# A change to a kernel

A Trainium2 kernel in raw Bass. Each change is traced through the code before it is run; then its result is given, and at the end why.

## The inputs

From the reference program:

~~~python
D_MODEL = 1024
BATCH = 1
SEQ = 512
DEPTH = 2
CHUNK = 64
EPS = 1e-6
HEAD_DIM = 64
ATTN_WIDTH = D_MODEL // 2
ATTN_HEADS = ATTN_WIDTH // HEAD_DIM
ROPE_DIM = HEAD_DIM // 4
ROPE_THETA = 500000.0
IDX_HEADS = 4
IDX_DIM = 64
IDX_SCALE = (IDX_DIM ** -0.5) * (IDX_HEADS ** -0.5)
TOPK_MAX = 256
QBLOCK = 64
CONV_WIDTH = D_MODEL // 2
CONV_GROUPS = 8
CONV_K = 3
N_BRANCH = 2
MLP_HIDDEN = 4 * D_MODEL
PROJ_SIZES = (ATTN_WIDTH, ATTN_WIDTH, ATTN_WIDTH, IDX_HEADS * IDX_DIM, IDX_DIM, IDX_HEADS,
              CONV_WIDTH, CONV_WIDTH, CONV_WIDTH, N_BRANCH * D_MODEL)
IN_COLS = sum(PROJ_SIZES)
DEPTH_2 = 1
ATTN_WIDTH_2 = D_MODEL // 2
ATTN_HEAD_DIM = 64
N_ATTN_HEADS = ATTN_WIDTH_2 // ATTN_HEAD_DIM
MLSTM_WIDTH = D_MODEL - ATTN_WIDTH_2
N_MLSTM_HEADS = 4
MLSTM_HEAD_DIM = MLSTM_WIDTH // N_MLSTM_HEADS
MLSTM_CHUNK = 64
CONV_WIDTH_2 = 4
DILATED_PATTERNS = ((128, 1), (512, 4), (2048, 16))
ATTN_BLOCK = 128
ATTN_SCALE = ATTN_HEAD_DIM ** -0.5
N_MOD = 6
def setup_inputs(seed=0):
    out = dict(first_inputs(seed))
    for name, value in second_inputs(seed + 1).items():
        if name != "x":
            out[name + "_2"] = value
    return out
def setup_inputs(seed=0):
    import zlib
    import numpy as np
    out = dict(_drawn_inputs(seed))
    spreads = {}
    factors = {'g_mix_2': 5.21,
     'b_conv_2': 64.0,
     'b_igate_2': 64.0,
     'q_norm_g_2': 8.0,
     'k_norm_g_2': 8.0,
     'mlstm_norm_g_2': 22.047,
     'g_ffn_2': 11.193}
    for name, (base, spread) in spreads.items():
        noise = np.random.default_rng([zlib.crc32(name.encode()), seed]).standard_normal(out[name].shape)
        drawn = base * np.exp(spread * noise) if base else spread * noise
        out[name] = __import__('jax').numpy.asarray(drawn.astype(out[name].dtype))
    for name, factor in factors.items():
        out[name] = (out[name] * factor).astype(out[name].dtype)
    return out
~~~

## The kernel

This version passes the check below. Parts that the changes do not touch are left out, as marked.

~~~python
import numpy as np
from contextlib import ExitStack
import concourse.bass as bass
from concourse import mybir
F32 = mybir.dt.float32
F32R = mybir.dt.float32r
ALU = mybir.AluOpType
ACT = mybir.ActivationFunctionType
AX_X = mybir.AxisListType.X
P = 128
S = 512
D = 1024
KT = D // P
LAYERS = 2
HEADS, HD = 8, 64
# ... lines 16 to 23 left out
FF_TILES = [8, 8, 6]
# ... lines 25 to 33 left out
C_QA, C_KA, C_VA, C_IF, C_QM, C_KM, C_VM, C_OG, C_OUT, C_FF = 0, 2, 4, 6, 7, 9, 11, 13, 15, 19
HEAD2_SLOTS = [t for t in range(2 * C_IF, 2 * C_OUT) if t != 2 * C_IF + 1]
F_ROW, LOW_ROW = 32, 64
IF_ROWS = LOW_ROW + F_ROW + MH
# ... lines 38 to 43 left out
def feed_forward():
    plan, j, hid = [], C_FF, 0
    for nt in FF_TILES:
        for b in range(nt + 4):
            kind = "down" if b >= nt else "up" if b % 2 else "gate"
            plan.append((j + b, kind, hid, b, nt))
        j, hid = j + nt + 4, hid + nt
# ... lines 51 to 67 stand in the diff
    for t, b in enumerate(SECOND_BANKS):
        j = C_FF + (t - T_FF) // 2
        if t >= T_FF and j in FAST:
# ... lines 71 to 78 left out
BANK_USES, FAST_USES = bank_uses()
# ... lines 80 to 83 left out
TRI = [0, 128, 384, 768, 1280]
TRT = [0, 512, 896, 1152, 1280]
ROPE_SLOT = [0, 1, 2, 4, 5, 6, 7, 8, 9, 10, 11]
ROPE_GROUPS = ((0, 3), (3, 7), (7, 11))
ROTARY = HD // 4
# ... lines 89 to 112 left out
    before = first_tile(B_MLP) // 4
# ... lines 114 to 117 left out
def two_blocks(nc, weights, ada, c_rows, consts, rope, tri_bias, mult_bias, tri_mask, layer_params, params, x_in, selectors, out):
    with ExitStack() as ctx:
        def sb(name, shape, dt=F32, scope=ctx):
            return scope.enter_context(nc.sbuf_tensor(name, shape, dt))
        sb("front", [P, (ROW - FIRST_FREE % ROW) // 4])
        x = sb("x", [P, KT, S])
        a_hi = sb("a_hi", [P, KT, S], F32R)
        a_lo = sb("a_lo", [P, KT, S], F32R)
# ... lines 126 to 156 left out
        late_raw = sb("late_raw", [P, HK * HS], F32, twelve)
# ... lines 158 to 168 left out
        b_hi = sb("b_hi", [P, KT, S], F32R, two)
        b_lo = sb("b_lo", [P, KT, S], F32R, two)
        two.close()
# ... lines 172 to 178 stand in the diff
        yc_all = sb("yc", [P, KT * S + 2 * TT * MH], F32, four)
        four.close()
        five = ExitStack()
        ws = sb("ws", [P, 2, 2, HK * P], F32R, five)
        sums_ff = sb("sums", [P, 7, HS], F32, five)
        p1_ff = sb("p1_copy", [P, HS], F32, five)
# ... lines 185 to 187 left out
        xs2_m = sb("xs2_m", [P, 2, HK, HS], F32R, ten)
        ws1_m = sb("ws1_m", [P, 2, HK * P], F32R, ten)
# ... lines 190 to 211 left out
        def sem(name):
            return ctx.enter_context(nc.semaphore(name))
# ... lines 214 to 222 left out
        w_hi_ready = sem("w_hi_ready")
# ... lines 224 to 270 left out
        h_hi = sem("h_hi")
# ... lines 272 to 336 left out
        t_hi = sem("t_hi")
        t_split = sem("t_split")
        raw_copied = sem("raw_copied")
# ... lines 340 to 345 stand in the diff
        s_split = sem("s_split")
        s1_split = sem("s1_split")
        late_hi = sem("late_hi")
# ... lines 349 to 353 left out
        def wcols(t, slot, deep, kt, c0, n):
            return t[:, slot, :].rearrange("p (k c) -> p k c", k=deep)[:, kt, c0:c0 + n]
# ... lines 356 to 383 left out
        def rotary(r, e):
            group = [r < end for _, end in ROPE_GROUPS].index(True)
            at = ROTARY * (2 * (r - ROPE_GROUPS[group][0]) + e)
# ... lines 387 to 389 left out
        def other_half(r, e, half_):
            group = rope_of(r)
            at = ROTARY * (2 * (r - ROPE_GROUPS[group][0]) + e) + half_ * ROTARY // 2
            of = HD * e + (1 - half_) * ROTARY // 2
            return rope_tiles[r][of:of + ROTARY // 2, :], rope_other[group][at:at + ROTARY // 2, :]
        def quad(w, slot, u, kh):
            return w[:, slot, :].rearrange("p (k c) -> p k c", k=KT)[:, HK * kh:HK * (kh + 1), u * P:(u + 1) * P]
        def in_bank(b):
            return ps[b][:, :].rearrange("p (k c) -> p k c", k=HK)
        def by_depth(t):
            return t.rearrange("p (k c) -> p k c", k=HK)
        MLP, FF = 0, 1
        sum_parts = [[[by_depth(t[:, e, :]) for e in range(2)] for t in place]
                     for place in ((ws1_m, ws2_m, ws4_m), (ws[:, 0, :, :], ws[:, 1, :, :], ws4))]
        x_sums = [[[t[:, e, :, :] for e in range(2)] for t in place] for place in ((xs[1], xs[2], xs2_m), xs[0:3])]
# ... lines 405 to 411 stand in the diff
            [*(xs_raw[:, i, 1, :] for i in range(3)), late_raw[:, :]])]
        s1_raw = [by_depth(bias[:, P:P + HK * P]), by_depth(bias[:, 0:HK * P])]
        g_flat = g[:, 0:4, :].rearrange("p a b -> p (a b)")
        sums = [g_flat[:, 0:7 * HS].rearrange("p (a b) -> p a b", a=7), sums_ff[:, :, :]]
        p1_copy = [g_flat[:, 7 * HS:8 * HS], p1_ff[:, :]]
        result = [[t[:, 2 * u:2 * u + 2, :].rearrange("p a b -> p (a b)") for u in range(2)] for t in sums]
        first_sq = [ps[b][:, :] for b in (3, 4, 5, 7)] * 2
        def f32(ap):
            return ap.bitcast(F32)
        @block.sync
        def _(sync):
# ... lines 423 to 447 left out
            for n in range(2, BLOCKS):
                sync.wait_ge(w_lo_ready, 4 * (n - 1))
                if n - 2 in FAST_BLOCKS:
                    sync.wait_ge(s_sum, 4 * FAST_BLOCKS.index(n - 2) + 8)
# ... lines 452 to 461 left out
        def _(pool):
# ... lines 463 to 470 left out
            def split(n, s):
                pool.wait_ge(w_hi_ready, n - 1)
                for e in range(4):
                    low_piece(s, e)
            def split_gates(n, s):
                pool.wait_ge(w_hi_ready, n - 1)
                raw, hi = (m[:, s, :].rearrange("p (k c) -> p k c", k=KT)[:, :, LOW_ROW:IF_ROWS] for m in (w_raw, w_hi))
                nc.gpsimd.tensor_tensor(hi, raw, f32(hi), ALU.subtract).then_inc(w_lo_ready, 4)
# ... lines 479 to 481 left out
            def split_fast(n, k_):
                s = n % 2
                pool.wait_ge(w_hi_ready, n - 1)
# ... lines 485 to 488 left out
                hi, lo = sum_parts[site][0]
                nc.gpsimd.tensor_tensor(lo, s1_raw[site], f32(hi), ALU.subtract).then_inc(s1_split, 1)
# ... lines 491 to 493 left out
            def x_sum_low(l, i):
                hi, lo = x_sums[MLP][i]
                pool.wait_ge(t_hi, nth(l, 4, T_ORDER.index(i)))
                nc.gpsimd.tensor_tensor(lo, x_sums_f32[MLP][i], f32(hi), ALU.subtract).then_inc(t_split, 1)
# ... lines 498 to 520 left out
        def _(pe):
# ... lines 522 to 529 left out
            def product(o, s, deep, depth, c0, m, hi, lo, low, tiles=1, between=None, at=5, slots=None):
                slots = slots or range(depth)
# ... lines 532 to 544 left out
            def tile_pair(o, s, src, ready, low, depth=KT, deep=None, slots=None):
                slots = slots or range(depth)
# ... lines 547 to 600 left out
            def scores(L, pair, part):
# ... lines 602 to 605 left out
                for i, e in SCORE_ORDER[part]:
                    rows = slice(HD * e, HD * e + HD)
# ... lines 608 to 629 left out
            def beside(L, s):
# ... lines 631 to 637 left out
                if LOGIT_SLOT <= s < LOGIT_SLOT + IDX_HEADS:
# ... lines 639 to 643 left out
                    for i, e in LOGIT_ORDER[part]:
                        rows = slice(HD * e, HD * e + HD)
# ... lines 646 to 662 left out
            def fast_block(L, site, k_, j, uses, src=(a_hi, a_lo), moving=None, depth=HK, moving_ready=None):
                s = j % 2
                b11, b21, b22 = ([m[:, HK * kh:HK * (kh + 1), HS * th:HS * (th + 1)] for m in src]
                                 for kh, th in ((0, 0), (1, 0), (1, 1)))
                def raw(u, kh):
                    return [quad(w, s, u, kh) for w in (w_hi, w_lo)]
                def part(o, form, moving):
                    (fh, fl), (mh, ml) = form, moving
                    for kt in range(depth):
                        nc.tensor.matmul(o, fh[:, kt, :], mh[:, kt, :], start=kt == 0, stop=False)
                        nc.tensor.matmul(o, fh[:, kt, :], ml[:, kt, :], start=False, stop=False)
                        last = nc.tensor.matmul(o, fl[:, kt, :], mh[:, kt, :], start=False, stop=kt == depth - 1)
                    return last
                def low_ready(i):
                    pe.wait_ge(w_lo_ready, nth(L, 4 * LAYER_BLOCKS, 4 * j + i))
                def free(b):
                    pe.wait_ge(bank_free[b], nth(L, LAYER_BANKS, uses[b]))
                def x_sum_ready(i):
                    if k_ == 0:
                        pe.wait_ge(t_split, nth(L, 4, T_ORDER.index(i)))
                left, right = slice(0, HS), slice(HS, S)
                forms, moving, moving_ready = sum_parts[site], moving or x_sums[site], moving_ready or x_sum_ready
                free(0)
                low_ready(0)
                part(ps[0][:, left], raw(0, 0), b11).then_inc(part_done, 1)
                free(1)
                low_ready(1)
                part(ps[1][:, left], raw(0, 1), b21).then_inc(part_done, 1)
                pe.wait_ge(s_split, fast_nth(L, k_, 2, 1))
                moving_ready(1)
                part(ps[1][:, right], forms[1], moving[1]).then_inc(part_done, 1)
                free(2)
                pe.wait_ge(s1_split, fast_nth(L, k_, 1, 2))
                moving_ready(0)
                part(ps[2][:, left], forms[0], moving[0]).then_inc(part_done, 1)
                low_ready(2)
                moving_ready(2)
                part(ps[2][:, right], raw(1, 0), moving[2]).then_inc(part_done, 1)
                free(3)
                pe.wait_ge(s_split, fast_nth(L, k_, 2, 2))
                part(ps[3][:, left], forms[2], b22).then_inc(part_done, 1)
# ... lines 704 to 709 stand in the diff
            with pe.Fori(0, LAYERS) as L:
                for j in range(B_MLP):
                    s, t = j % 2, first_tile(j)
                    low = low_parts(L, 4 * j)
                    if j == B_IK:
                        tile(L, t, s, KT, 0, a_hi, a_lo, low, m=HD + IDX_HEADS, tiles=2,
                             between=lambda: sum_squares(L, 0), at=7)
# ... lines 717 to 998 left out
            tile_pair([ps[n][:, :] for n in range(4)], (C_OUT + 2) % 2, (a_hi, a_lo),
                      lambda kt: pe.wait_ge(m_split, kt + 1), lows[2], depth=AT)
            for n in range(4):
                t = T_OUT + KT + 4 + n
                pe.wait_ge(bank_free[n], nth(L, LAYER_BANKS, BANK_USES[t]))
                product(ps[n][:, :], (C_OUT + 3) % 2, AT, AT, n * P, P, lambda kt: a_hi[:, kt, :], lambda kt: a_lo[:, kt, :],
# ... lines 1005 to 1011 stand in the diff
                    if j in FAST:
                        fast_block(L, FF, FAST.index(j), j, FAST_USES[j])
                        j += 1
# ... lines 1015 to 1019 left out
                    if j == C_FF + 1:
                        for u in range(2):
                            pe.wait_ge(bank_free[2 + u], nth(L, LAYER_BANKS, BANK_USES[t + u]))
                        tile_pair((ps[2][:, :], ps[3][:, :]), j % 2, (a_hi, a_lo), normed_ready(1), low)
                        j += 1
                        continue
                    for u in range(2):
                        tile(L, SECOND_BANKS[t + u], j % 2, KT, u * P, a_hi, a_lo, low, uses=BANK_USES[t + u])
                    j += 1
                for b in range(4):
                    t = T_FF + 2 * (j - C_FF)
                    low = low_parts(L, 4 * j)
                    if b == 0:
                        for u in range(2):
                            pe.wait_ge(bank_free[SECOND_BANKS[t + u]], nth(L, LAYER_BANKS, BANK_USES[t + u]))
                        tile_pair([ps[SECOND_BANKS[t + u]][:, :] for u in range(2)], j % 2, (b_hi, b_lo),
                                  lambda kt: pe.wait_ge(h_split, nth(L, 8 * CHUNKS, hid + kt)), low, depth=nt, deep=KT,
                                  slots=slots)
# ... lines 1038 to 1045 stand in the diff
                        tile(L, SECOND_BANKS[t + u], j % 2, KT, u * P, b_hi, b_lo, low, depth=nt, uses=BANK_USES[t + u],
                             slots=slots)
                    j += 1
                hid += nt
        @block.scalar
        def _(act):
            def w_split(L, n, at=0):
                act.wait_ge(w_loaded[n % 2], nth(L, LAYER_BLOCKS // 2, at * 4 + n // 2, 16))
                nc.scalar.activation(w_hi[:, n % 2, :], w_raw[:, n % 2, :], ACT.Copy).then_inc(w_hi_ready, 1)
            def x_parts(n, gain, square_first=False):
                if square_first:
                    nc.scalar.activation(g[:, n % 2, :], x[:, n, :], ACT.Square).then_inc(x_sq, 1)
                nc.scalar.activation(a_hi[:, n, :], x[:, n, :], ACT.Copy, scale=gain).then_inc(x_hi, 1)
# ... lines 1059 to 1082 left out
            def pair_out(L, pair):
                act.wait_ge(pair_done, nth(L, AT, pair))
                nc.scalar.activation(q[:, pair, :], ps[7][:, :], ACT.Copy).then_inc(pair_copied, 1)
            def y_high(L, i):
                act.wait_ge(pair_copied, nth(L, AT, i))
                nc.scalar.activation(y_hi[:, i, :], q[:, i, :], ACT.Copy).then_inc(y_hi_ready, 1)
            act.dma_start(sp[:, :], params).then_inc(params_loaded, 16)
            def first_piece(s, e):
                piece = slice(e * BLK // 4, (e + 1) * BLK // 4)
                nc.scalar.activation(w_hi[:, s, piece], w_raw[:, s, piece], ACT.Copy).then_inc(first_hi, 1)
# ... lines 1093 to 1115 left out
            def beside(L, s, t):
                b = t % 4
                if s < 2:
                    nc.scalar.activation(iq[:, s, :], ps[b][:, :], ACT.Copy).then_inc(bank_free[b], 1)
# ... lines 1120 to 1131 left out
                if 2 * B_CONV <= s < 2 * B_G1 and (s - 2 * B_CONV) % 6 >= 4:
                    i = 2 * ((s - 2 * B_CONV) // 6) + s % 2
                    act.wait_ge(cy_ready, nth(L, AT, i))
                    nc.scalar.activation(y_hi[:, i, :], g[:, 6 + s % 2, :], ACT.Copy).then_inc(cy_hi, 1)
# ... lines 1136 to 1154 left out
            def raw_copies(L, k_, f):
# ... lines 1156 to 1158 left out
                nc.scalar.activation(in_bank(5), quad(w_raw, f % 2, 0, 0), ACT.Copy).then_inc(raw_copied, 1)
            def column_high(f, u):
                raw, hi = (m[:, f % 2, :].rearrange("p (k c) -> p k c", k=KT)[:, :, u * P:(u + 1) * P] for m in (w_raw, w_hi))
                return nc.scalar.activation(hi, raw, ACT.Copy)
            def p1_copy_out(L, site, k_):
                act.wait_ge(part_done, fast_nth(L, k_, 6, 7))
                act.wait_ge(p1_used, fast_nth(L, k_, 1, 1))
                nc.scalar.activation(p1_copy[site], ps[0][:, 0:HS], ACT.Copy).then_inc(p1_copied, 1)
# ... lines 1167 to 1172 left out
            def late_parts(L, site, k_, f):
                act.wait_ge(s_sum, fast_nth(L, k_, 4, 6))
                column_high(f, 1).then_inc(late_hi, 1)
# ... lines 1176 to 1182 left out
            for L in range(LAYERS):
                for j in range(B_MLP):
                    t0, t1 = first_tile(j), first_tile(j + 1)
# ... lines 1186 to 1199 left out
                    if j == B_V + 1:
# ... lines 1201 to 1203 left out
                        act.wait_ge(tile_done, nth(L, LAYER_TILES, t1 - 1))
# ... lines 1205 to 1209 left out
                    for t in range(t0, t1):
# ... lines 1211 to 1218 left out
                        elif j < B_MIX:
                            n = t - first_tile(B_YATT)
                            act.wait_ge(merged_ready, nth(L, KT, n))
                            nc.scalar.activation(b_hi[:, n, :], g[:, n, :], ACT.Copy, scale=0.5).then_inc(merged_hi, 1)
# ... lines 1223 to 1232 left out
                def h_high(c, m):
                    act.wait_ge(h_ready, nth(L, 8 * CHUNKS, c * 8 + m))
                    nc.scalar.activation(b_hi[:, m, :], g[:, 6 + m % 2, :], ACT.Copy).then_inc(h_hi, 1)
# ... lines 1236 to 1239 left out
                def near_far(n):
                    if n == 0:
                        act.wait_ge(rms_ready, nth(L, 2, 1))
                    if n >= 2:
                        act.wait_ge(t_used, nth(L, HK, n - 2))
                    nc.scalar.activation(g[:, n % 2, :], x[:, n, :], ACT.Copy, scale=lp[:, LP_GMLP + n:LP_GMLP + n + 1])
                    nc.scalar.activation(ps[4 + n % 2][:, :], x[:, HK + n, :], ACT.Copy,
                                         scale=lp[:, LP_GMLP + HK + n:LP_GMLP + HK + n + 1]).then_inc(t_near, 1)
                def fast_ups(c):
                    at = B_MLP + 8 * c
                    for b in range(UP):
                        k_ = UP * (c - 1) + b
                        if b + 1 < UP:
                            column_high(at + b + 1, 0).then_inc(w_hi_ready, 1)
# ... lines 1254 to 1269 left out
                        for u in range(2):
# ... lines 1271 to 1274 left out
                            nc.scalar.activation(b_hi[:, m, :], result[MLP][u], ACT.Square).then_inc(h_hi, 1)
# ... lines 1276 to 1298 left out
                def downs(c):
                    last, then = c == CHUNKS - 1, B_MLP + 8 * c + 8
                    for n in range(8, 16):
# ... lines 1302 to 1307 left out
                        if not last and n == 13:
                            column_high(then, 0).then_inc(w_hi_ready, 1)
# ... lines 1310 to 1330 left out
            nc.scalar.activation(shift_parts[:, :, 0], mod[:, 0:KT], ACT.Copy).then_inc(shift_hi, 1)
            act.wait_ge(ms_ready, nth(L, 1, 0))
            nc.scalar.activation(qcol[:, 1, 0:2 * TT], qcol[:, 0, 0:2 * TT], ACT.Sqrt).then_inc(root_ready, 1)
            def modulated(base, shift):
                for n in range(KT):
                    act.wait_ge(xm_ready, base + n + 1)
                    e = base // KT
                    if n == (5, 3)[e]:
                        act.wait_ge(shift_done, e + 1)
                        nc.scalar.activation(shift_row, ps[7][0:2, 0:2 * P], ACT.Copy).then_inc(shift_copied, 1)
# ... lines 1341 to 1357 left out
            for j in range(C_OUT):
                for u in range(2):
# ... lines 1360 to 1364 left out
                    elif j in (C_VA, C_VM):
                        if u:
                            act.wait_ge(v_halves, nth(L, 1, (C_VA, C_VM).index(j)))
# ... lines 1368 to 1389 left out
                    if j in (C_VA + 1, C_VM + 1):
                        first = C_VA if j < C_IF else C_VM
                        for tt in (2 * u, 2 * u + 1):
# ... lines 1393 to 1398 left out
                            nc.scalar.activation(dst, src, ACT.Copy).then_inc(bank_free[n % 4], 1)
# ... lines 1400 to 1415 left out
                    if t == 2 * C_VM + 5:
                        act.wait_ge(m_rows, 1)
                        nc.scalar.activation(row_parts[0:MH, :], row_g, ACT.Copy).then_inc(row_hi, 1)
# ... lines 1419 to 1437 left out
            def m_high(h):
                act.wait_ge(m_out, h + 1)
                nc.scalar.activation(a_hi[:, h, :], g[:, 4 + h, :], ACT.Copy, scale=mgain[:, h:h + 1]).then_inc(m_hi, 1)
# ... lines 1441 to 1454 left out
            nc.scalar.activation(y_hi[:, AT - 1, :], ps[7][:, :], ACT.Copy).then_inc(y_hi_ready, 1)
# ... lines 1456 to 1473 left out
            nc.scalar.activation(shift_parts[:, :, 0], mod[:, 3 * KT:4 * KT], ACT.Copy).then_inc(shift_hi, 1)
            for n in range(KT):
# ... lines 1476 to 1480 left out
                nc.scalar.activation(b_hi[:, n, :], x[:, n, :], ACT.Copy, scale=gs[:, KT + n:KT + n + 1]).then_inc(gate_hi, 1)
# ... lines 1482 to 1486 left out
            def next_weights(j):
                f = j + 1
                if f not in FAST:
                    w_split(L, f)
# ... lines 1491 to 1500 stand in the diff
                    first_fast(f)
                    return
                late_parts(L, FF, FAST.index(f), f)
            def first_fast(f):
                act.wait_ge(h_ready, nth(L, 8 * CHUNKS, 1))
                x_sum_high(L, FF, 1)
                evict(f - 1, 0)
                x_sum_high(L, FF, 0)
                sum_high(L, FF, 0, 1)
                evict(f - 1, 1)
                sum_high(L, FF, 0, 0)
                act.wait_ge(s_sum, fast_nth(L, 0, 4, 6))
                column_high(f, 1).then_inc(late_hi, 1)
# ... lines 1514 to 1529 stand in the diff
                elif kind == "gate":
                    n = hid + b + u
                    if n >= 2:
                        act.wait_ge(h_ready, nth(L, 8 * CHUNKS, n - 2))
                    if j in FAST:
                        act.wait_ge(results_made, FAST.index(j) + 1)
                        nc.scalar.activation(g[:, 4 + u, :], result[FF][u], ACT.Silu, scale=(1.0, -1.0)[u]).then_inc(silu_done, 1)
                    else:
                        nc.scalar.activation(g[:, 4 + u, :], ps[SECOND_BANKS[t + u]][:, :], ACT.Silu).then_inc(silu_done, 1)
                        act.drain().then_inc(bank_free[SECOND_BANKS[t + u]], 1)
# ... lines 1540 to 1548 stand in the diff
                elif j in FAST:
                    p1_copy_out(L, FF, FAST.index(j))
                if j != FAST[0] - 1:
                    for u in range(2):
                        evict(j, u)
        @block.vector
        def _(dve):
            def tt(out_, a, b_, op):
                return nc.vector.tensor_tensor(out_, a, b_, op)
# ... lines 1558 to 1609 left out
            def low_part(L, n, k_, gain):
                dve.wait_ge(x_hi, nth(L, 2 * KT, k_))
                nc.vector.scalar_tensor_tensor(a_lo[:, n, :], x[:, n, :], gain, f32(a_hi[:, n, :]), ALU.mult,
                                               ALU.subtract).then_inc(x_split, 1)
# ... lines 1614 to 1626 left out
            nc.vector.memset(f32(b_hi[:, 0, 0:2 * P]), 0.0).then_inc(warm_set, 1)
# ... lines 1628 to 1636 left out
            for n in range(KT):
# ... lines 1638 to 1640 left out
                nc.vector.scalar_tensor_tensor(a_lo[:, n, :], x[:, n, :], gain, f32(a_hi[:, n, :]), ALU.mult,
                                               ALU.subtract).then_inc(x_split, 1)
# ... lines 1643 to 1668 left out
            def y_low(L, i):
                dve.wait_ge(y_hi_ready, nth(L, AT, i))
                tt(y_lo[:, i, :], q[:, i, :], f32(y_hi[:, i, :]), ALU.subtract).then_inc(y_split, 1)
# ... lines 1672 to 1677 left out
            def convolve(L, s):
                pair, kind, e = (s - 2 * B_CONV) // 6, (s - 2 * B_CONV) % 6 // 2, s % 2
# ... lines 1680 to 1699 left out
            def beside(L, s, t):
# ... lines 1701 to 1752 left out
                if s in TOPK_SLOT:
                    rows = [bias[:, TRI[i]:TRI[i + 1]] for i in range(1, TT)]
# ... lines 1755 to 1760 left out
                    if s == TOPK_SLOT[-1]:
                        left = bias[:, TRI[1]:]
                        nc.vector.tensor_scalar(left, left, 0.5 * (TAKEN + OUTSIDE), NEG, ALU.is_gt, ALU.mult)
                        dve.drain()
                if 2 * B_CONV <= s < 2 * B_G1 and (s - 2 * B_CONV) % 6 >= 4:
                    i = 2 * ((s - 2 * B_CONV) // 6) + s % 2
                    dve.wait_ge(cy_hi, nth(L, AT, i))
                    tt(y_lo[:, i, :], g[:, 6 + s % 2, :], f32(y_hi[:, i, :]), ALU.subtract).then_inc(cy_split, 1)
# ... lines 1769 to 1795 left out
            def x_sums_low(L, site, *which):
                for i in which:
                    hi, lo = x_sums[site][i]
                    dve.wait_ge(t_hi, nth(L, 4, T_ORDER.index(i)))
                    nc.vector.scalar_tensor_tensor(lo, x_sums_f32[site][i], (1.0, -1.0)[i % 2], f32(hi), ALU.mult, ALU.subtract
                                                   ).then_inc(t_split, 1)
            def weight_sums(L, site, k_, f):
                a11, a12, a21, a22 = (quad(w_raw, f % 2, u, kh) for u in range(2) for kh in range(2))
                dve.wait_ge(raw_copied, fast_nth(L, k_, 1, 1))
                dve.wait_ge(s1_split, fast_nth(L, k_, 1, 1))
                tt(s1_raw[site], in_bank(4), a22, ALU.add).then_inc(s_sum, 1)
                tt(a21, in_bank(4), a11, ALU.add).then_inc(s_sum, 1)
                dve.drain()
                tt(in_bank(6), in_bank(5), s1_raw[site], ALU.add).then_inc(s_sum, 1)
                dve.drain()
                tt(in_bank(7), in_bank(6), a12, ALU.add).then_inc(s_sum, 1)
            def sum_low(L, site, k_, i):
                dve.wait_ge(s_hi, fast_nth(L, k_, 3, (2, 1, 3)[i]))
                hi, lo = sum_parts[site][i]
                tt(lo, in_bank((5, 6, 7)[i]), f32(hi), ALU.subtract).then_inc(s_split, 1)
# ... lines 1816 to 1823 left out
            def middle_sums(L, site, k_):
# ... lines 1825 to 1828 left out
                tt(to[:, 3, :], ps[2][:, 0:HS], to[:, 6, :], ALU.add).then_inc(bank_free[2], 1)
# ... lines 1830 to 1832 left out
            with dve.Fori(0, LAYERS) as L:
                for j in range(B_YATT):
                    t0, t1 = first_tile(j), first_tile(j + 1)
                    for u in range(2):
                        beside(L, 2 * j + u, t0 + u if t1 - t0 == 2 else t0 + 2 * u + 1)
                def merged_low(n):
                    dve.wait_ge(merged_hi, nth(L, KT, n))
                    nc.vector.scalar_tensor_tensor(b_lo[:, n, :], g[:, n, :], 0.5, f32(b_hi[:, n, :]), ALU.mult,
                                                   ALU.subtract).then_inc(merged_split, 1)
# ... lines 1842 to 1867 left out
                def chunk(c):
                    last_chunk = c == CHUNKS - 1
                    first, at = first_tile(B_MLP) + c * 16, B_MLP + 8 * c
# ... lines 1871 to 1891 left out
                    def h_low(n):
                        dve.wait_ge(h_ready, nth(L, 8 * CHUNKS, c * 8 + n))
                        dve.wait_ge(h_hi, nth(L, 8 * CHUNKS, c * 8 + n))
                        tt(b_lo[:, n, :], g[:, 6 + n % 2, :], f32(b_hi[:, n, :]), ALU.subtract).then_inc(h_split, 1)
                        dve.drain()
                    def t_forms(n):
                        t1, t2, t3, t4 = (m[:, n, :] for m in x_sums_f32[MLP])
                        near, far = g[:, n % 2, :], ps[4 + n % 2]
                        dve.wait_ge(t_near, nth(L, HK, n))
# ... lines 1901 to 1997 left out
            def modulated(base, e, shift):
                def xm_low(n):
                    dve.wait_ge(xm_hi, base + n + 1)
                    nc.vector.scalar_tensor_tensor(a_lo[:, n, :], g[:, 4 + n % 2, :], mod[:, shift + n:shift + n + 1],
                                                   f32(a_hi[:, n, :]), ALU.add, ALU.subtract).then_inc(xm_split, 1)
# ... lines 2003 to 2041 left out
            for j in range(C_OUT):
                for u in range(2):
# ... lines 2044 to 2052 left out
                    if j == C_IF:
                        dve.wait_ge(tile_done, nth(L, LAYER_TILES, t))
                        row, col, at = (row_b, SP_BF, F_ROW) if u else (row_a, SP_BI, 0)
# ... lines 2056 to 2112 left out
            tt(y_lo[:, AT - 1, :], ps[7][:, :], f32(y_hi[:, AT - 1, :]), ALU.subtract).then_inc(y_split, 1)
# ... lines 2114 to 2143 left out
            def m_low(h):
                dve.wait_ge(m_hi, h + 1)
                nc.vector.scalar_tensor_tensor(a_lo[:, h, :], g[:, 4 + h, :], mgain[:, h:h + 1], f32(a_hi[:, h, :]),
                                               ALU.mult, ALU.subtract).then_inc(m_split, 1)
# ... lines 2148 to 2191 left out
            def gate_low(n):
                dve.wait_ge(gate_hi, n + 1)
                nc.vector.scalar_tensor_tensor(b_lo[:, n, :], x[:, n, :], gs[:, KT + n:KT + n + 1], f32(b_hi[:, n, :]),
                                               ALU.mult, ALU.subtract).then_inc(gate_split, 1)
# ... lines 2196 to 2216 left out
            def x_sums_raw():
# ... lines 2218 to 2220 left out
                for n in range(HK):
                    t1, t2, t3, t4 = (m[:, n, :] for m in x_sums_f32[FF])
                    near, far = cs_rope[:, 0, :], cs_rope[:, 1, :]
# ... lines 2224 to 2227 left out
                    last = [tt(t1, near[:, 0:HS], near[:, HS:S], ALU.subtract)]
                    dve.drain()
                    last.append(nc.vector.scalar_tensor_tensor(t2, far[:, HS:S], far_shift, t1, ALU.add, ALU.add))
                    last.append(nc.vector.scalar_tensor_tensor(t3, far[:, HS:S], apart[:, n:n + 1], near[:, HS:S],
                                                               ALU.add, ALU.subtract))
                    dve.drain()
                    last.append(nc.vector.scalar_tensor_tensor(t4, far[:, 0:HS], far_shift, t2, ALU.add, ALU.subtract))
                    if n == HK - 1:
                        for done in last:
                            done.then_inc(t_raw, 1)
                    dve.drain()
# ... lines 2239 to 2267 stand in the diff
                if j in FAST:
                    if kind == "up":
                        dve.wait_ge(silu_done, hid + b + 1)
# ... lines 2271 to 2292 stand in the diff
                        dve.wait_ge(silu_done, n + 1)
                        silu = g[:, u if n < 2 else 4 + u, :]
                        if j in FAST:
                            nc.vector.scalar_tensor_tensor(g[:, 6 + u, :], result[FF][u], (1.0, -1.0)[u], silu, ALU.mult, ALU.mult)
                        else:
                            dve.wait_ge(tile_done, nth(L, LAYER_TILES, t + u))
                            b_ = SECOND_BANKS[t + u]
                            tt(g[:, 6 + u, :], ps[b_][:, :], silu, ALU.mult).then_inc(bank_free[b_], 1)
# ... lines 2301 to 2312 stand in the diff
                        gate = mod[:, 5 * KT + n:5 * KT + n + 1]
                        if j in FAST:
                            nc.vector.scalar_tensor_tensor(x[:, n, :], result[FF][u], (gate, minus_gate[:, n:n + 1])[u],
                                                           x[:, n, :], ALU.mult, ALU.add)
                        else:
                            dve.wait_ge(tile_done, nth(L, LAYER_TILES, t + u))
                            nc.vector.scalar_tensor_tensor(x[:, n, :], ps[SECOND_BANKS[t + u]][:, :], gate, x[:, n, :],
                                                           ALU.mult, ALU.add).then_inc(bank_free[SECOND_BANKS[t + u]], 1)
# ... lines 2321 to 2327 stand in the diff
    ang = np.arange(S, dtype=np.float32)[:, None] * inv[None, :]
    c = np.zeros((P, 2, S), np.float32)
    for f in range(P):
# ... lines 2331 to 2349 left out
def kernel(**inputs):
# ... lines 2351 to 2376 left out
    for at in (0, LOW_ROW):
        wif[:, at:at + MH], wif[:, at + F_ROW:at + F_ROW + MH] = w[:, 3584:3588], w[:, 3588:3592]
# ... lines 2379 to 2382 left out
    at = 0
    for nt in FF_TILES:
        for i in range(0, nt, 2):
# ... lines 2386 to 2392 stand in the diff
    assert weights.shape[0] == BLOCKS
    def cols(vec):
        return vec.reshape(-1, P).T
# ... lines 2396 to 2400 left out
    def rows4(vec, at=0):
        full = np.zeros((P, 1), vec.dtype)
        full[at:at + MH, 0] = vec
# ... lines 2404 to 2436 left out
~~~

## The check

Each version is built for the chip and then run in the instruction-level simulator with its race detector on. The run must end, and the outputs must be finite and agree with the reference within bounds. A version can fail by a data race, a semaphore race, a deadlock, NaN or inf, wrong values, a read of memory that it has not written, or a refusal by the build. The simulator fills memory that was never written with NaN and refuses most reads of bytes that still belong to an earlier tile. The race detector takes semaphore waits and drains, with what follows from them, as order. Queue order serves between TensorE's matmuls and transposes, except in the row-tile case below; on another engine it does not order a compute instruction's write after an earlier compute instruction's read, whatever the distance. It also counts as data races, when nothing orders them, two engines on one PSUM bank and 32-partition quadrant, reads included; two matmuls from different row tiles of one tiling mode into one bank and quadrant; and two Pool instructions in which different Q7 cores both read or both write the same 16 partitions, the cores being counted from each operand's start partition. A wait on an engine's compute instruction covers its earlier compute instructions. Most reads of SBUF or PSUM bytes last written under another tensor's name are refused, padding included.

## Change 1, to the kernel above

~~~diff
--- before.py
+++ after.py
@@ -51,17 +51,18 @@
     return plan
 def fast_kind(j, kind, hid, b, nt):
     if kind == "down":
-        return 0 < b - nt < (3 if nt == FF_TILES[-1] else 4)
+        return hid > 0 and 0 < b - nt < (3 if nt == FF_TILES[-1] else 4)
     return j >= C_FF + 5
-FIRST_DOWNS = [j for j, kind, hid, b, nt in feed_forward() if b == nt]
+FIRST_DOWNS = [j for j, kind, hid, b, nt in feed_forward() if b == nt and hid > 0]
+H_ROWS = [sum(n // 2 for n in FF_TILES[1:1 + e]) for e in range(len(FF_TILES))]
 FAST = [plan[0] for plan in feed_forward() if fast_kind(*plan)]
 UP = 4
 LAYER_FAST = UP * (CHUNKS - 1)
 FAST_BLOCKS = [l * LAYER_BLOCKS + B_MLP + 8 * c + b for l in range(LAYERS) for c in range(1, CHUNKS) for b in range(UP)]
 FAST_BLOCKS += [LAYERS * LAYER_BLOCKS + j for j in FAST]
 HK, HS = KT // 2, S // 2
-def h_slot(n, nt):
-    return n if n < nt // 2 else HK + n - nt // 2
+def h_slot(n):
+    return n // 2 + n % 2 * HK
 T_ORDER = (1, 0, 2, 3)
 def bank_uses():
     count, tiles, fast = [0] * 4, [], {}
@@ -172,7 +173,8 @@
         one.enter_context(nc.sbuf_tensor("region_1", [P, 2 * KT * S], F32))
         ctx.enter_context(one)
         thirteen = ExitStack()
-        hs = [sb(f"hs{i}", [P, 2, HK, HS], F32R, thirteen) for i in range(2)]
+        hs_all = sb("hs", [P, 2, 2, HK, HS], F32R, thirteen)
+        hs = [hs_all[:, i, :, :, :] for i in range(2)]
         thirteen.close()
         hs_raw = sb("hs_raw", [P, 2, 2, HK * HS])
         four = ExitStack()
@@ -340,6 +342,8 @@
         ht_raw = sem("ht_raw")
         ht_hi = sem("ht_hi")
         ht_split = sem("ht_split")
+        ht_last_hi = sem("ht_last_hi")
+        ht_last = sem("ht_last")
         s_sum = sem("s_sum")
         p1_used = sem("p1_used")
         s_hi = sem("s_hi")
@@ -405,7 +409,7 @@
         for place in x_sums:
             place.append([m[:, 0:HK, HS:S] for m in (a_hi, a_lo)])
         h_sums = [[[t[:, e, :, :] for e in range(2)] for t in (xs[3], *hs)] + [[m[:, 0:HK, HS:S] for m in place]]
-                  for place in ((b_hi, b_lo), (b_hi, b_lo), (a_hi, a_lo))]
+                  for place in ((b_hi, b_lo), (a_hi, a_lo))]
         h_sums_f32 = [t.rearrange("p (n t) -> p n t", n=HK) for t in (xs_raw[:, 3, 1, :], hs_raw[:, 0, 1, :], hs_raw[:, 1, 1, :], late_raw[:, :])]
         x_sums_f32 = [[t.rearrange("p (n t) -> p n t", n=HK) for t in place] for place in (
             (xs_raw[:, 1, 1, :], xs_raw[:, 2, 1, :], yc_all[:, 4 * S:6 * S], g[:, 2:4, :].rearrange("p a b -> p (a b)")),
@@ -704,6 +708,11 @@
                 low_ready(3)
                 moving_ready(3)
                 part(ps[3][:, right], raw(1, 1), moving[3]).then_inc(tile_done, 2)
+            def h_sum_ready(part_, i):
+                if i == 3:
+                    pe.wait_ge(ht_last, part_ + 1)
+                else:
+                    pe.wait_ge(ht_split, H_ROWS[part_ + 1])
             pe.wait_ge(warm_set, 1)
             for _ in range(WARM_UP):
                 nc.tensor.matmul(ps[6][:, 0:2 * P], f32(b_hi[:, 0, 0:P]), f32(b_hi[:, 0, 0:2 * P]), start=True, stop=True)
@@ -1005,7 +1014,7 @@
                         lows[3])
             j, hid = C_FF, 0
             for part_, nt in enumerate(FF_TILES):
-                slots = [h_slot(n, nt) for n in range(nt)]
+                slots = [h_slot(n) for n in range(nt)]
                 for b in range(nt):
                     t = T_FF + 2 * (j - C_FF)
                     low = low_parts(L, 4 * j)
@@ -1038,8 +1047,8 @@
                         j += 1
                         continue
                     if j in FAST:
-                        fast_block(L, FF, FAST.index(j), j, FAST_USES[j], (b_hi, b_lo), h_sums[part_], nt // 2,
-                                   lambda i: pe.wait_ge(ht_split, 4 * part_ + T_ORDER.index(i) + 1))
+                        fast_block(L, FF, FAST.index(j), j, FAST_USES[j], (b_hi, b_lo), h_sums[part_ - 1], nt // 2,
+                                   lambda i: h_sum_ready(part_ - 1, i))
                         j += 1
                         continue
                     for u in range(2):
@@ -1491,10 +1500,8 @@
                     if j in FAST:
                         p1_copy_out(L, FF, FAST.index(j))
                     return
-                column_high(f, 0).then_inc(w_hi_ready, 1)
-                if j in FIRST_DOWNS:
-                    for i in T_ORDER[0:3]:
-                        h_sum_high(FIRST_DOWNS.index(j), i)
+                if j not in FIRST_DOWNS:
+                    column_high(f, 0).then_inc(w_hi_ready, 1)
                 if j in FAST:
                     p1_copy_out(L, FF, FAST.index(j))
                 if f == FAST[0]:
@@ -1514,16 +1521,23 @@
                 x_sum_high(L, FF, 2)
                 sum_high(L, FF, 0, 2)
                 x_sum_high(L, FF, 3)
-            def h_sum_high(part_, i):
-                act.wait_ge(ht_raw, 4 * part_ + T_ORDER.index(i) + 1)
-                deep = FF_TILES[part_] // 2
-                nc.scalar.activation(h_sums[part_][i][0][:, 0:deep, :], h_sums_f32[i][:, 0:deep, :], ACT.Copy).then_inc(ht_hi, 1)
+            def h_row_high(n):
+                act.wait_ge(ht_raw, n + 1)
+                i = n if n < H_ROWS[1] else n - H_ROWS[1]
+                nc.scalar.activation(h_sums[0][0][0][:, i, :], h_sums_f32[0][:, i, :], ACT.Copy)
+                nc.scalar.activation(hs_all[:, :, 0, i, :], hs_raw[:, :, 1, i * HS:(i + 1) * HS], ACT.Copy).then_inc(ht_hi, 1)
+            def h_last_high(part_):
+                deep = FF_TILES[1 + part_] // 2
+                nc.scalar.activation(h_sums[part_][3][0][:, 0:deep, :], h_sums_f32[3][:, 0:deep, :], ACT.Copy
+                                     ).then_inc(ht_last_hi, 1)
             def evict(j, u):
                 _, kind, hid, b, nt = feed_forward()[j - C_FF]
                 t = T_FF + 2 * (j - C_FF)
                 act.wait_ge(tile_done, nth(L, LAYER_TILES, t + u))
                 if j + 2 in FAST and u == (j not in FAST):
                     raw_copies(L, FAST.index(j + 2), j + 2)
+                    if j + 1 in FIRST_DOWNS:
+                        column_high(j + 2, 0).then_inc(w_hi_ready, 1)
                 if j == C_FF:
                     act.wait_ge(gate_scaled, u + 1)
                     nc.scalar.activation(g[:, u, :], g[:, u, :], ACT.Silu, bias=shift_sum[:, u:u + 1]).then_inc(silu_done, 1)
@@ -1540,9 +1554,11 @@
                 elif kind == "up":
                     n = hid + b - 1 + u
                     act.wait_ge(h_ready, nth(L, 8 * CHUNKS, n))
-                    nc.scalar.activation(b_hi[:, h_slot(n - hid, nt), :], g[:, 6 + u, :], ACT.Copy).then_inc(h_hi, 1)
+                    nc.scalar.activation(b_hi[:, h_slot(n - hid), :], g[:, 6 + u, :], ACT.Copy).then_inc(h_hi, 1)
+                    if hid > 0 and u == 1:
+                        h_row_high(H_ROWS[FF_TILES.index(nt, 1) - 1] + (b - 1) // 2)
                 if j in FIRST_DOWNS and u == 1:
-                    h_sum_high(FIRST_DOWNS.index(j), T_ORDER[3])
+                    h_last_high(FIRST_DOWNS.index(j))
             for j in range(C_FF, SECOND_BLOCKS):
                 if C_FF + 2 <= j < SECOND_BLOCKS - 1:
                     next_weights(j)
@@ -2239,29 +2255,34 @@
             for j, kind, hid, b, nt in feed_forward():
                 t = T_FF + 2 * (j - C_FF)
                 def h_low(n):
-                    at = h_slot(n - hid, nt)
+                    at = h_slot(n - hid)
                     dve.wait_ge(h_hi, nth(L, 8 * CHUNKS, n))
                     tt(b_lo[:, at, :], g[:, 6 + n % 2, :], f32(b_hi[:, at, :]), ALU.subtract).then_inc(h_split, 1)
-                def h_forms(n):
-                    far, i = divmod(n, nt // 2)
+                def h_forms(i):
                     t1, t2, t3, t4 = (m[:, i, :] for m in h_sums_f32)
-                    left, right = g[:, 6 + n % 2, 0:HS], g[:, 6 + n % 2, HS:S]
-                    if far == 0:
-                        tt(t1, left, right, ALU.subtract)
-                        nc.vector.tensor_copy(t3, right)
-                        return
-                    nc.vector.scalar_tensor_tensor(t2, right, -1.0, t1, ALU.mult, ALU.subtract)
-                    tt(t3, right, t3, ALU.subtract)
+                    (near_l, near_r), (far_l, far_r) = ((g[:, 6 + e, 0:HS], g[:, 6 + e, HS:S]) for e in range(2))
+                    tt(t1, near_l, near_r, ALU.subtract)
+                    tt(t3, far_r, near_r, ALU.subtract)
                     dve.drain()
-                    nc.vector.scalar_tensor_tensor(t4, left, -1.0, t2, ALU.mult, ALU.subtract)
-                def h_sum_low(i):
-                    hi, lo = (m[:, 0:nt // 2, :] for m in h_sums[FIRST_DOWNS.index(j)][i])
-                    dve.wait_ge(ht_hi, 4 * FIRST_DOWNS.index(j) + T_ORDER.index(i) + 1)
-                    tt(lo, h_sums_f32[i][:, 0:nt // 2, :], f32(hi), ALU.subtract).then_inc(ht_split, 1)
+                    nc.vector.scalar_tensor_tensor(t2, far_r, -1.0, t1, ALU.mult, ALU.subtract)
+                    dve.drain().then_inc(ht_raw, 1)
+                    nc.vector.scalar_tensor_tensor(t4, far_l, -1.0, t2, ALU.mult, ALU.subtract)
+                def h_row_low(n):
+                    i = n if n < H_ROWS[1] else n - H_ROWS[1]
+                    dve.drain()
+                    dve.wait_ge(ht_hi, n + 1)
+                    hi, lo = (m[:, i, :] for m in h_sums[0][0])
+                    tt(lo, h_sums_f32[0][:, i, :], f32(hi), ALU.subtract)
+                    tt(hs_all[:, :, 1, i, :], hs_raw[:, :, 1, i * HS:(i + 1) * HS], f32(hs_all[:, :, 0, i, :]), ALU.subtract
+                       ).then_inc(ht_split, 1)
+                def h_last_low(part_):
+                    hi, lo = (m[:, 0:nt // 2, :] for m in h_sums[part_][3])
+                    dve.wait_ge(ht_last_hi, part_ + 1)
+                    tt(lo, h_sums_f32[3][:, 0:nt // 2, :], f32(hi), ALU.subtract).then_inc(ht_last, 1)
                 if j == FAST[0] - 3:
                     x_sums_raw()
                 k_ = FAST.index(j) if j in FAST else -1
-                if j + 1 in FAST:
+                if j + 1 in FAST and j not in FIRST_DOWNS:
                     weight_sums(L, FF, FAST.index(j + 1), j + 1)
                 if j == FAST[0] - 1:
                     x_sums_low(L, FF, 1)
@@ -2271,22 +2292,19 @@
                     first_sums(L, FF, k_)
                 if j + 1 in FAST:
                     sum_low(L, FF, FAST.index(j + 1), 1)
-                if j in FIRST_DOWNS:
-                    h_sum_low(1)
-                    h_sum_low(0)
                 if j == FAST[0] - 1:
                     x_sums_low(L, FF, 0, 2)
                 if j in FAST:
                     middle_sums(L, FF, k_)
                 if j + 1 in FAST:
                     sum_low(L, FF, FAST.index(j + 1), 2)
-                if j in FIRST_DOWNS:
-                    h_sum_low(2)
                 if j == FAST[0] - 1:
                     x_sums_low(L, FF, 3)
                 if j in FAST:
                     last_sums(L, FF, t)
                     dve.drain().then_inc(results_made, 1)
+                if j + 1 in FIRST_DOWNS:
+                    weight_sums(L, FF, FAST.index(j + 2), j + 2)
                 if kind == "up":
                     for u in range(2):
                         n = hid + b - 1 + u
@@ -2301,12 +2319,10 @@
                         dve.drain().then_inc(h_ready, 1)
                     for u in range(2):
                         h_low(hid + b - 1 + u)
-                    for u in range(2):
-                        h_forms(b - 1 + u)
-                    if j + 1 in FIRST_DOWNS:
-                        dve.drain().then_inc(ht_raw, 4)
-                    else:
-                        dve.drain()
+                    if hid > 0:
+                        h_forms((b - 1) // 2)
+                        h_row_low(H_ROWS[FF_TILES.index(nt, 1) - 1] + (b - 1) // 2)
+                    dve.drain()
                 if kind == "down":
                     for u in range(2):
                         n = 2 * (b - nt) + u
@@ -2321,7 +2337,7 @@
                         if nt == FF_TILES[-1]:
                             dve.drain().then_inc(x_final, 1)
                 if j in FIRST_DOWNS:
-                    h_sum_low(3)
+                    h_last_low(FIRST_DOWNS.index(j))
 def rope_constants():
     half = HD // 8
     inv = (1.0 / (np.float32(500000.0) ** (np.arange(0, 2 * half, 2, dtype=np.float32) / np.float32(2 * half)))).astype(np.float32)
@@ -2386,7 +2402,7 @@
             parts += [blocks(a[m][0][:, at + P * i:at + P * i + 256]) for m in ("w_gate_2", "w_up_2")]
         rows = np.zeros((D, D), w.dtype)
         for n in range(nt):
-            rows[P * h_slot(n, nt):P * h_slot(n, nt) + P] = a["w_down_2"][0][at + P * n:at + P * n + P]
+            rows[P * h_slot(n):P * h_slot(n) + P] = a["w_down_2"][0][at + P * n:at + P * n + P]
         parts += [blocks(rows)]
         at += P * nt
     weights = np.concatenate(parts)
~~~

### Trace

1. The diff, hunk by hunk:
- `fast_kind`, `FIRST_DOWNS`, `H_ROWS`, `h_slot`: part 0's downs become ordinary, and h is interleaved as `n // 2 + n % 2 * HK`.
- `hs_all` replaces two `hs{i}` tensors over `hs_raw`.
- New semaphores `ht_last_hi`, `ht_last`.
- `h_sums` has two places.
- PE: `h_sum_ready`, slots, and the fast downs' `h_sums[part_ - 1]`.
- ACT: `next_weights` skips column 0 after a first down. `evict` makes that column one block earlier. `h_row_high` and `h_last_high` replace `h_sum_high`.
- DVE: `h_forms` works per row pair, with `h_row_low` and `h_last_low`; `weight_sums` for j+2 moves to before the first down.
- Host: rows are packed by the new `h_slot`.

2. Plan. FF_TILES is 8, 8, 6 and C_FF is 19. Part 0 is 19..26 with downs 27..30; part 1 is 31..38 with downs 39..42; part 2 is 43..48 with downs 49..52. FAST is 24..26, 31..38, 40..42, 43..48, 50, 51. FIRST_DOWNS is [39, 49]. H_ROWS is [0, 4, 7]. `FF_TILES.index(8, 1) - 1` is 0 and `index(6, 1) - 1` is 1, so the rows are 0..3 and 4..6, seven in all.

3. Is the slot map consistent? For nt=8 the slots are 0,4,1,5,2,6,3,7; for nt=6 they are 0,4,1,5,2,6. Host rows, ACT `b_hi`, DVE `b_lo` and the PE's slots use the same function. A fast down of depth 3 reads rows 0..2 and 4..6, all written. The ordinary `product` waits by weight piece are in omitted lines. The old nt=6 list already skipped slot 3, so index and slot already differed there, and nothing printed contradicts the new order.

4. Is `hs_all` the same memory as `hs_raw`? 2*2*4*256*4 is 16384 bytes in both. `hs_all[:, :, 0, i, :]` and `hs_raw[:, :, 1, i*HS:(i+1)*HS]` are both [P, 2, 256]. Raw data sits in the e=1 half and is replaced in place by the low part, so the names agree at each read.

5. Algebra of `h_forms`: t1 = nl - nr, t3 = fr - nr, t2 = -fr - t1, t4 = -fl - t2. The removed code gave the same values. The near row is g[6] (even n) and the far row is g[7] (odd n), matching slots i and HK+i.

6. Could the in-place lows destroy something? t4 reads t2. `h_row_low` drains before it writes, then waits `ht_hi >= n + 1`, and ACT's second copy covers its first. This is closed. PE waits `ht_split` 4 for part 1 and 7 for part 2, and the totals are 4 and 7. Part 2's overwrite at block 44 follows `tile_done` of 44, which follows PE's reads in 42.

7. Does the moved `weight_sums` hang? In block 38 DVE computes sums for 40 after `results_made`. It waits `raw_copied`, raised by ACT in `evict(38, 0)`. Before that ACT needs `tile_done` of 38, already raised by PE in one step of 2, and block 40's load. That load needs the low parts of blocks up to 38 and 38's sums. Neither depends on DVE's later `h_ready`, so there is no cycle. ACT raises `w_hi_ready` for 39 in `next_weights(38)` and for 40 in `evict(38, 0)`, in that order, and `next_weights(39)` skips it. `a21` is column u=1, so DVE's write does not meet `column_high(40, 0)`.

8. Who orders the last form, t4? The write:
`dve.drain().then_inc(ht_raw, 1)`
`nc.vector.scalar_tensor_tensor(t4, far_l, -1.0, t2, ...)`
The increment is before t4, and t4 lies in `late_raw`. The reader is `h_last_high`:
`nc.scalar.activation(h_sums[part_][3][0]..., h_sums_f32[3][:, 0:deep, :], ...)`.
It contains no wait; the removed `h_sum_high` waited `ht_raw` after a drain behind every form.

9. Rows 0..2 of part 1 are covered, because row 3's `ht_raw` of 4 follows them. For row 3 in block 38, the DVE order is `results_made`, `weight_sums(40)`, `h_ready`, `h_low` (h_split to 16), t1/t3, t2, the `ht_raw` drain, t4, `h_row_low`. DVE signals after t4 are `ht_split` (read by PE in block 40), then block 39's `s_split` and bank frees.

10. Does ACT consume one of those before `h_last_high(0)` in `evict(39, 1)`? `tile_done` of 39 comes from PE, which needed block 38's bank frees and `h_split` to 16, all before t4. `late_parts` waits `s_sum` for 40, now produced before `h_forms` since `weight_sums` moved. `h_row_high(3)` waits `ht_raw` 4, also before t4.

11. One possible cover is `raw_copies(41)`, whose first lines are omitted. It writes banks 4 and 5. Their DVE readers are in `weight_sums(40)`, signalled by `s_sum`, again in block 38. `sum_low` is called on the printed lines for 1 and 2 only, hence banks 6 and 7; PE's `s_split` waits also count two per block. Form 0 comes from `s1_raw` on Pool. So the copies need no `s_split`. The printed `s_sum` counts carry an offset of 4, which fits a wait for the previous block's sums there. If an omitted wait takes `s_split` of block 40 instead, t4 would be covered; the printed lines give no reason for it.

12. The same holds at blocks 48/49, row 2 of part 2: t4 follows the seventh `ht_raw`, and after it `h_last_high(1)` is behind only `late_parts` for block 50, `tile_done` and `raw_copies(51)`.

13. `h_last_high` writing b_hi's or a_hi's right half is safe: `tile_done` of 39 or 49 closes PE's reads. `h_last_low` waits `ht_last_hi`, and PE waits `ht_last`.

14. Weighing. Counts, slots, values and progress hold. The open access is ACT's read of `late_raw` row 3 against DVE's t4 write, two engines with no printed increment and wait between them. Timing would probably give right values, but the detector takes only waits and drains as order. The forecast is a data race, with the omitted wait in `raw_copies` as the main doubt.

Verdict before the run: it fails with a data race (chance of passing: 36 in 100).

### Result

The version failed with a data race.

~~~text
RaceCondition: Single-core race (core 0)
READ(late_raw) without proper synchronization with prior op WRITE(late_raw) which is DVE instruction #1987, but this READ is only synchronized with DVE instructions through #1986.
Prior Instruction I-17092 : DVE TensorScalarPtr out=[dt.float32@late_raw_set+768:[[1024, 128], [1, 256]]] in=[dt.float32@g_set+3584:[[4096, 128], [1, 256]], -1, dt.float32@hs_raw_set+1792:[[4096, 128], [1, 256]]] op0=AluOpType.mult reverse0=False op1=AluOpType.subtract reverse1=False apply_transpose=False is_tensor_scalar_addr=False is_scalar_tensor_tensor=True is_tensor_tensor_scan=False negate_second_output=False 
Current Instruction I-13616 : ACT Activation out=[dt.float32r@b_hi_set+256:[[4096, 128], [512, 4], [1, 256]]] in=[dt.float32@late_raw_set:[[1024, 128], [1, 1024]], 0, 1, 0] func=ActivationFunctionType.Copy  update:S[ht_last_hi]++1
~~~

## Trying a fix

Step 8 found it: DVE #1987 is the `t4` write at `late_raw_set+768`, row 3; the `ht_hi`-side READ is `h_last_high`, synchronized through #1986, the `t2` write ahead of the drain raising `ht_raw`. Raising `ht_raw` at the drain after `t4` covers rows of both parts, step 12's included.

~~~diff
--- before.py
+++ after.py
@@ -2266,9 +2266,9 @@
                     dve.drain()
                     nc.vector.scalar_tensor_tensor(t2, far_r, -1.0, t1, ALU.mult, ALU.subtract)
-                    dve.drain().then_inc(ht_raw, 1)
+                    dve.drain()
                     nc.vector.scalar_tensor_tensor(t4, far_l, -1.0, t2, ALU.mult, ALU.subtract)
                 def h_row_low(n):
                     i = n if n < H_ROWS[1] else n - H_ROWS[1]
-                    dve.drain()
+                    dve.drain().then_inc(ht_raw, 1)
                     dve.wait_ge(ht_hi, n + 1)
                     hi, lo = (m[:, i, :] for m in h_sums[0][0])
~~~

`h_row_low` directly follows `h_forms`, so its drain now completes all four forms before `ht_raw` rises. `h_row_high` waits for that count, and `h_last_high` follows it on ACT. The count stays one per row, seven in all, and `t4` waits for nothing from ACT, so no cycle arises. The remaining risk is a second fault in blocks 40 to 52, which the stopped run did not check; the printed waits there look complete. Chance of passing: 84 in 100.

The patched version passed the check.

The pass confirms the order at both parts' `late_raw` reads; the patched version was not run on a chip. It cures the fault. The cause's "`ht_hi`-side READ" is wrong: the READ in the message raises `ht_last_hi`. Given up is the overlap of `t4` with ACT's copies of its row. A separate increment after `t4`, awaited in `h_last_high`, would keep that overlap.

## Why change 1 failed

The check's rule decides: between engines only waits and drains, with what follows from them, give order. Before the change, `h_sum_high` waited for `ht_raw`, raised by a drain behind all forms.

The Trainium skill's architecture overview calls unsynchronised concurrent access to the same memory a real hazard. Here ACT also waits for `tile_done` of block 39 before the read, but none of that block's matmuls waits for `t4`; whether a chip would meet harm was not tried.

The trace in hindsight. The forecast was right, and step 8 decided it; steps 9 and 10 picked row 3 of part 1. Step 11 rested on the left-out first lines of `raw_copies`; the result settles that nothing there covers `t4`. Step 3 left the ordinary `product` waits open; the patched version keeps the slot order and passes, so they hold. Step 12's second site, blocks 48/49 with `ht_raw` 7, is not in the failing run's message; in the patched version the moved increment covers it too. Step 14's remark that values would probably be right is a guess, not run.

To carry over. When a bulk handoff is split into per-row increments, check that every write of the row, the last form included, stands before an increment that its reader waits for, directly or through a chain of other waits. Check too that a reader moved to a new helper keeps a wait covering the last row, its own or an earlier one on its engine.
